# A change to a kernel

A Trainium2 kernel in Tile. Each change is traced through the code before it is run; then its result is given, and at the end why.

## The inputs

From the reference program:

~~~python
D_MODEL = 1024
BATCH = 1
SEQ = 512
DEPTH = 4
N_MIXERS = 3
D_FF = 4 * D_MODEL
Q_BLOCK = 128
ROPE_BASE = 10000.0
EPS = 1e-6
NEG_INF = -1e30
MLA_HEADS = 8
MLA_Q_RANK = 256
MLA_KV_RANK = 128
MLA_NOPE = 128
MLA_ROPE = 64
MLA_V = 128
SB_HEADS = 16
SB_HEAD_DIM = D_MODEL // SB_HEADS
RET_HEADS = 4
RET_KEY_DIM = D_MODEL // RET_HEADS
RET_VAL_DIM = 2 * D_MODEL // RET_HEADS
RET_CHUNK = 128
N_MLA_LAYERS = (DEPTH + 2) // 3
N_SB_LAYERS = (DEPTH + 1) // 3
N_RET_LAYERS = DEPTH // 3
DEPTH_2 = 1
HEAD_DIM = 64
ROPE_DIMS = HEAD_DIM // 4
ROPE_THETA = 500000.0
NORM_EPS = 1e-6
NEG_INF_2 = -1e30
NSA_HEADS = 8
NSA_KV_GROUPS = 2
NSA_Q_PER_KV = NSA_HEADS // NSA_KV_GROUPS
CMP_BLOCK = 32
CMP_STRIDE = 16
CMP_HIDDEN = 256
SLC_BLOCK = 64
SLC_TOPN = 16
FORCE_SCORE = 1e3
WIN = 512
NSA_QBLOCK = 64
DIL_PATTERNS = ((128, 1), (512, 4), (2048, 16))
DIL_GROUPS = len(DIL_PATTERNS)
DIL_HEADS_PER_GROUP = 4
DIL_WIDTH = DIL_HEADS_PER_GROUP * HEAD_DIM
DIL_BLOCK = 128
def setup_inputs(seed=0):
    out = dict(first_inputs(seed))
    for name, value in second_inputs(seed + 1).items():
        if name != "x":
            out[name + "_2"] = value
    return out
def setup_inputs(seed=0):
    import zlib
    import numpy as np
    out = dict(_drawn_inputs(seed))
    spreads = {}
    factors = {'mla_q_norm': 4.087,
     'ret_gn_g': 2.841,
     'norm1_g_2': 5.163,
     'nsa_q_norm_2': 8.0,
     'nsa_k_norm_2': 8.0,
     'cmp_pe_k_2': 8.0,
     'cmp_pe_v_2': 7.553,
     'dil_q_norm_2': 8.0,
     'dil_k_norm_2': 8.0,
     'norm2_g_2': 13.544}
    for name, (base, spread) in spreads.items():
        noise = np.random.default_rng([zlib.crc32(name.encode()), seed]).standard_normal(out[name].shape)
        drawn = base * np.exp(spread * noise) if base else spread * noise
        out[name] = __import__('jax').numpy.asarray(drawn.astype(out[name].dtype))
    for name, factor in factors.items():
        out[name] = (out[name] * factor).astype(out[name].dtype)
    return out
~~~

## The kernel

This version passes the check below. Parts that the changes do not touch are left out, as marked.

~~~python
import math
import numpy as np
import concourse.bass as bass
import concourse.tile as tile
from concourse import mybir
F32 = mybir.dt.float32
F32R = mybir.dt.float32r
BF = mybir.dt.bfloat16
I32 = mybir.dt.int32
U32 = mybir.dt.uint32
AF = mybir.ActivationFunctionType
OP = mybir.AluOpType
AX = mybir.AxisListType
PSUM = bass.MemoryType.PSUM
D = 1024
# ... lines 16 to 21 stand in the diff
TWO_PI_1 = 6.28125
TWO_PI_2 = float(np.float32(2 * math.pi - 6.28125))
TWO_PI_2 = float(np.frombuffer(np.uint32(np.float32(2 * math.pi - 6.28125).view(np.uint32) & 0xFFFFF000).tobytes(), np.float32)[0])
TWO_PI_3 = 2 * math.pi - TWO_PI_1 - TWO_PI_2
MAGIC = 12582912.0
def f32(t):
    return t.bitcast(F32)
def weave(*lists):
    items = []
    for li, l in enumerate(lists):
        for k, f in enumerate(l):
            items.append(((k + 0.5) / len(l), li, k, f))
    for it in sorted(items, key=lambda z: z[:3]):
        it[3]()
def along(*lists):
    items = []
    for li, l in enumerate(lists):
        total, at = sum(z[1] for z in l), 0.0
        for k, (f, n) in enumerate(l):
            items.append(((at + 0.5 * n) / total, li, k, f))
            at += n
    return [it[3] for it in sorted(items, key=lambda z: z[:3])]
class Net:
    def __init__(self, tc, a, out, upto=99):
        self.tc, self.nc, self.a, self.out, self.upto = tc, tc.nc, a, out, upto
        self.wx, self.wxn, self.wn, self.rn = None, 0, 0, 0
        self.wide, self.sn, self.nn, self.wtag = False, 0, 0, None
        self.sct = ["hnat"]
    def mm3(self, out, l, r, start, stop):
        mm = self.nc.tensor.matmul
        mm(out, l[0], r[0], start=start, stop=False)
        mm(out, l[0], r[1], start=False, stop=False)
        mm(out, l[1], r[0], start=False, stop=stop)
    def mm2(self, out, l, r, start, stop):
        self.nc.tensor.matmul(out, l, r[0], start=start, stop=False)
        self.nc.tensor.matmul(out, l, r[1], start=False, stop=stop)
    def join(self, dst, ps):
        self.nc.scalar.activation(dst, ps[64:128], AF.Copy)
        self.nc.vector.tensor_add(dst, ps[0:64], dst)
    def split(self, hi, lo, src, hi_eng="act", lo_eng="dve"):
        nc = self.nc
        if hi_eng == "act":
            nc.scalar.activation(hi, src, AF.Copy)
        else:
            nc.vector.tensor_copy(hi, src)
        if lo_eng == "dve":
            nc.vector.tensor_sub(lo, src, f32(hi))
        else:
            nc.gpsimd.tensor_sub(lo, src, f32(hi))
    def stage(self):
        self.sn += 1
        if self.wide and self.sn % 10 in (1, 4, 6, 9):
            return self.g.tile([128, 1024], F32, tag="mod", bufs=4, name="ug")
        if self.wide and self.sn % 10 in (2, 5, 8):
            return self.g.tile([128, 1024], F32, tag="y", bufs=4, name="uy")
        return self.g.tile([128, 1024], F32, tag="wst", bufs=3, name="wst")
    def wload(self, src, k, n, lo_eng="pool", x=None):
        nc = self.nc
        st = self.stage()
        nc.sync.dma_start(st[:, : k * n], src)
        if x is None:
            self.wn += 1
            x = self.wn % (3 + self.wxn) >= 3
        pool, bufs = (self.wx, self.wxn) if x and self.wxn else (self.g, 3)
        th, tl = ("whi", "wlo") if pool is self.g or self.wtag is None else (self.wtag, self.wtag)
        hi = pool.tile([128, 1024], F32R, tag=th, bufs=bufs if th != tl else 3, name="whi")
        lo = pool.tile([128, 1024], F32R, tag=tl, bufs=bufs if th != tl else 3, name="wlo")
        self.split(hi[:, : k * n], lo[:, : k * n], st[:, : k * n], "act", lo_eng)
        v = lambda t: t[:, : k * n].rearrange("p (k n) -> p k n", k=k)
        return v(hi), v(lo)
    def rstd(self, parts, n, d):
        e = self.nc.vector
        sm = self.g.tile([128, 4, 8], F32, tag="rs", bufs=4, name="rs")
        h, y, b, u = (sm[:, j, :n] for j in range(4))
        if len(parts) == 2:
            e.tensor_tensor(u, parts[0], parts[1], op=OP.add)
            parts = [u]
        e.tensor_scalar(h, parts[0], 0.5 / d, 0.5 * EPS, op0=OP.mult, op1=OP.add)
        e.tensor_scalar(b.bitcast(I32), h.bitcast(I32), 1, None, op0=OP.arith_shift_right)
        e.tensor_scalar(y.bitcast(I32), b.bitcast(I32), -1.0, float(0x5F3759DF - 0x400000 - 2**31), op0=OP.mult, op1=OP.add)
        for _ in range(3):
            if n == 1:
                e.tensor_scalar(b, y, y, h, op0=OP.mult, op1=OP.mult)
            else:
                e.tensor_tensor(b, y, y, op=OP.mult)
                e.tensor_tensor(b, b, h, op=OP.mult)
            e.scalar_tensor_tensor(y, b, -1.5, y, op0=OP.add, op1=OP.mult)
        return y
    def small(self, shape, tag, bufs=4, dt=F32):
        return self.g.tile(shape, dt, tag=tag, bufs=bufs, name=tag)
    def sumsq(self, src, acc, n=1024):
        j = self.g.tile([128, 512], BF, tag="junk", bufs=1, name="junk")
        self.nc.scalar.activation(j[:, :n], src, AF.Square, accum_out=acc)
    def ps(self):
        return self.pp.tile([128, 512], F32, tag="ps", bufs=2, name="ps")
    def tp(self):
        return self.pp.tile([128, 512], F32, tag="tp", bufs=2, name="tp")
    def row_bank(self):
        self.rn += 1
        return self.ps() if self.rn % 2 else self.tp()
    def acc(self):
        return self.pp.tile([128, 512], F32, tag="acc", bufs=4, name="acc")
    def transpose_into(self, src_blocks, hi, lo, bank=None):
        nc = self.nc
        p = self.acc() if bank is None else bank
        n = len(src_blocks)
        for j, s in enumerate(src_blocks):
            nc.tensor.transpose(p[:, j * 128 : (j + 1) * 128], s, self.ident)
        pv = p[:, : n * 128]
        if len(hi.shape) == 3:
            pv = pv.rearrange("p (n c) -> p n c", n=n)
        self.split(hi, lo, pv)
    def setup(self):
        nc, g, a = self.nc, self.g, self.a
        ident = g.tile([128, 128], F32, tag="ident", bufs=1, name="ident")
        nc.sync.dma_start(ident, a["ident"])
# ... lines 138 to 144 stand in the diff
        self.cond = g.tile([128, 8], F32, tag="cond", bufs=1, name="cond")
        nc.scalar.activation(self.cond, c, AF.Silu)
        fr = g.tile([128, 3], F32, tag="fr", bufs=1, name="fr")
        nc.sync.dma_start(fr, a["freqs"])
        self.freqs, self.sgn = fr, fr[:, 2:3]
    def load_x(self):
        nc, g, a = self.nc, self.g, self.a
        self.x = []
        for t in range(4):
            xt = g.tile([128, 1024], F32, tag="x%d" % t, bufs=1, name="x%d" % t)
            nc.sync.dma_start(xt, a["x"][t])
            self.x.append(xt)
        m = g.tile([128, 1024], F32, tag="hnat", bufs=2, name="mtmp")[:, :256].rearrange("p (m c) -> p m c", m=2)
        nc.sync.dma_start(m, a["masks"].rearrange("m p c -> p m c"))
        self.masks = g.tile([128, 2, 128], BF, tag="masks", bufs=1, name="masks")
        nc.vector.tensor_copy(self.masks, m)
    def rope_tables(self, col, signed):
        nc = self.nc
        cs = self.g.tile([128, 1024], F32, tag="mod", bufs=4, name="cs")
        cos, sin = cs[:, :512], cs[:, 512:]
        ia = self.g.tile([128, 1024], F32, tag="hnat", bufs=2, name="ia")
        kr = self.g.tile([128, 1024], F32, tag="hnat", bufs=2, name="kr")
        pi, ang, k, r = ia[:, :512].bitcast(I32), ia[:, 512:], kr[:, :512], kr[:, 512:]
        nc.sync.dma_start(pi, self.a["positions"].to_broadcast([128, 512]))
        nc.vector.tensor_copy(ang, pi)
        nc.vector.tensor_scalar(ang, ang, self.freqs[:, col : col + 1], None, op0=OP.mult)
        e = nc.vector
        for t, off, add in ((cos, 0.25, math.pi / 2), (sin, 0.0, 0.0)):
            e.tensor_scalar(k, ang, 1 / (2 * math.pi), off, op0=OP.mult, op1=OP.add)
            e.tensor_scalar(k, k, MAGIC, -MAGIC, op0=OP.add, op1=OP.add)
            e.scalar_tensor_tensor(r, k, -TWO_PI_1, ang, op0=OP.mult, op1=OP.add)
            e.scalar_tensor_tensor(r, k, -TWO_PI_2, r, op0=OP.mult, op1=OP.add)
            e.scalar_tensor_tensor(r, k, -TWO_PI_3, r, op0=OP.mult, op1=OP.add)
            e.tensor_scalar(r, r, add, math.pi, op0=OP.add, op1=OP.min)
            e.tensor_scalar(r, r, -math.pi, None, op0=OP.max)
            nc.scalar.activation(t, r, AF.Sin)
        if signed:
            e.tensor_scalar(sin, sin, self.sgn, None, op0=OP.mult)
        return cos, sin
    def ada(self, i, m, first=None):
        nc, g, a = self.nc, self.g, self.a
        H = [slice(0, 512), slice(512, 1024)]
        if first:
            pool, cb = first
            row = pool.tile([1, 2, 1024], F32, tag="row", bufs=2, name="row")
            nc.sync.dma_start(row[:, 0], a["ada_b"][i, m : m + 1, :])
            if m == 1:
                nc.sync.dma_start(row[:, 1], a["norm_g"][i, 0:1, :])
            ps = [self.ps() for _ in range(2)]
            for k in range(8):
                st = pool.tile([128, 1024], F32, tag="aw", bufs=8, name="aw")
                nc.sync.dma_start(st, a["ada_w"][i, m, k])
                for h in range(2):
                    if k == 0:
                        nc.tensor.matmul(ps[h], self.ones[0:1], row[:, 0, H[h]], start=True, stop=False)
                    nc.tensor.matmul(ps[h], cb[:, k], st[:, H[h]], start=False, stop=k == 7)
            out = g.tile([128, 1024], F32, tag="mod", bufs=4, name="mod")
            for h in range(2):
                if m == 1:
                    pg = self.tp()
                    nc.tensor.matmul(pg, self.ones[0:1], row[:, 1, H[h]], start=True, stop=True)
                    nc.scalar.activation(out[:, H[h]], pg, AF.Copy)
                    nc.vector.scalar_tensor_tensor(out[:, H[h]], ps[h], 1.0, out[:, H[h]], op0=OP.add, op1=OP.mult)
                else:
# ... lines 209 to 236 stand in the diff
        lo = self.g.tile([128, 8, 512], F32R, tag="hTlo", bufs=1, name="hTlo")
        return hi, lo
    def pre_norm(self, t, A, B, hT, h=None, eng=("pool", "dve", "dve")):
        nc = self.nc
        x = self.x[t]
        ss = self.small([128, 2], "ss")
        if h is None:
            h = self.g.tile([128, 1024], F32, tag="hnat", bufs=2, name="hnat")
        H = [slice(0, 512), slice(512, 1024)]
        for q in range(2):
            self.sumsq(x[:, H[q]], ss[:, q : q + 1], 512)
            (nc.gpsimd if eng[0] == "pool" else nc.vector).tensor_mul(h[:, H[q]], x[:, H[q]], A[:, H[q]])
        r = self.rstd([ss[:, 0:1], ss[:, 1:2]], 1, D)
        sl = slice(t * 128, t * 128 + 128)
        for q in range(2):
            if B is None:
                nc.vector.tensor_scalar(h[:, H[q]], h[:, H[q]], r, None, op0=OP.mult)
            else:
                nc.vector.scalar_tensor_tensor(h[:, H[q]], h[:, H[q]], r, B[:, H[q]], op0=OP.mult, op1=OP.add)
            self.transpose_into(
                [h[:, (4 * q + j) * 128 : (4 * q + j + 1) * 128] for j in range(4)],
                hT[0][:, 4 * q : 4 * q + 4, sl], hT[1][:, 4 * q : 4 * q + 4, sl], self.tp())
    def post_norm(self, t, yG, ss2):
        nc = self.nc
        r = self.rstd([ss2[:, 0:1], ss2[:, 1:2]], 1, D)
        for q in range(2):
            H = slice(q * 512, q * 512 + 512)
            nc.vector.scalar_tensor_tensor(self.x[t][:, H], yG[:, H], r, self.x[t][:, H], op0=OP.mult, op1=OP.add)
    def mm_nat(self, lhs, unit, nk, evac, tail=8, lo_eng="pool", unit_k=2):
        nu = nk // unit_k
        nt = min(tail // unit_k, nu)
        for half in range(2):
            ps = [self.acc() for _ in range(4)]
            for u in range(nu - nt):
                w = self.wload(unit(half, u), unit_k, 512, lo_eng)
                for kk in range(unit_k):
                    k = u * unit_k + kk
                    for t in range(4):
                        self.mm3(ps[t], lhs(k, t), (w[0][:, kk], w[1][:, kk]), k == 0, False)
            ws = [self.wload(unit(half, u), unit_k, 512, lo_eng, x=(u - nu + nt < self.wxn)) for u in range(nu - nt, nu)]
            for t in range(4):
                for j, u in enumerate(range(nu - nt, nu)):
                    for kk in range(unit_k):
                        k = u * unit_k + kk
                        self.mm3(ps[t], lhs(k, t), (ws[j][0][:, kk], ws[j][1][:, kk]), k == 0, k == nk - 1)
                evac(t, half, ps[t])
    def y_tile(self):
        return self.g.tile([128, 1024], F32, tag="y", bufs=4, name="y")
    def ffn(self, i, hT, G, nxt, mid):
        nc, a = self.nc, self.a
        NCH, FT = 4, 8
        with self.tc.tile_pool(name="ffn%d" % i, bufs=1) as p:
            self.wx, self.wxn = p, 3
            y = [self.y_tile() for _ in range(4)]
            ss = [self.small([128, 2], "ss2", 4) for _ in range(4)]
            gs = {}
            def act(ft, ps):
                r = p.tile([128, 512], F32, tag="r", bufs=2, name="r")
                q = p.tile([128, 512], F32, tag="q", bufs=2, name="q")
                gh = p.tile([128, 512], F32R, tag="gh", bufs=8, name="gh")
                gl = p.tile([128, 512], F32R, tag="gl", bufs=8, name="gl")
                nc.scalar.activation(r, ps, AF.Relu)
                nc.scalar.activation(gh, r, AF.Square)
                nc.vector.tensor_mul(q, r, r)
                nc.vector.tensor_sub(gl, q, f32(gh))
                gs[ft] = (gh, gl)
            def mm1(c):
                fts = list(range(c * FT, c * FT + FT))
                if c == 0:
                    ws = [self.wload(a["w1"][i, ft], 8, 128) for ft in fts[:4]]
                    pss = [self.ps(), self.ps(), self.acc(), self.acc()]
                    for hh in range(2):
                        sl = slice(hh * 256, hh * 256 + 256)
                        for w, ps in zip(ws, pss):
                            for k in range(8):
                                self.mm3(ps[:, sl], (w[0][:, k], w[1][:, k]), (hT[0][:, k, sl], hT[1][:, k, sl]), k == 0, k == 7)
                    for ft, ps in zip(fts[:4], pss):
                        act(ft, ps)
                    fts = fts[4:]
                for ft in fts:
# ... lines 317 to 321 left out
            def mm2(c):
# ... lines 323 to 328 left out
                def evac(t, half, ps):
                    sl = slice(half * 512, half * 512 + 512)
                    if c == 0:
                        nc.scalar.activation(y[t][:, sl], ps, AF.Copy)
# ... lines 333 to 348 left out
    def rope_pair(self, pool, pa, pb, cos, sin):
        nc = self.nc
        uv = self.g.tile([128, 1024], F32, tag="hnat", bufs=2, name="uv")
# ... lines 352 to 356 left out
    def pair(self, pool, tag, bufs, shape=(128, 512)):
        return (pool.tile(list(shape), F32R, tag=tag + "h", bufs=bufs, name=tag + "h"),
                pool.tile(list(shape), F32R, tag=tag + "l", bufs=bufs, name=tag + "l"))
    def mla(self, j, hT, done, mid, cs, ws):
        nc, a, tc = self.nc, self.a, self.tc
        scale = 192.0 ** -0.5
        with tc.tile_pool(name="mla%d" % j, bufs=1) as p:
            self.wx, self.wxn = p, 2
            cos, sin = cs
            gn = self.g.tile([128, 1024], F32, tag="ng", bufs=1, name="gn")
            nc.sync.dma_start(gn[:, :384], a["mla_gn"][j : j + 1, :].to_broadcast([128, 384]))
# ... lines 368 to 370 left out
            def latent(t):
                sl = slice(t * 128, t * 128 + 128)
                ps = self.acc()
# ... lines 374 to 381 left out
                ln = self.g.tile([128, 1024], F32, tag="hnat", bufs=2, name="ln")
# ... lines 383 to 404 left out
            self.split(kpe[0], kpe[1], kr)
            wk = self.wload(a["mla_kv"][j, 0], 8, 128)
            V = [[None] * 4 for _ in range(2)]
            def make_v(hf):
                wv = self.wload(a["mla_kv"][j, 1, :, hf * 512 : hf * 512 + 512], 1, 512)
                for t in range(4):
                    ps = self.acc()
# ... lines 412 to 414 left out
                    self.split(vt[:, 0], vt[:, 1], ps)
# ... lines 416 to 420 left out
            def proj(h):
                def k_():
                    KK[h] = self.pair(p, "kk", 2)
                    ps = self.acc()
                    self.mm3(ps, (wk[0][:, h], wk[1][:, h]), (lat[0][:, 2], lat[1][:, 2]), True, True)
                    self.split(KK[h][0], KK[h][1], ps)
                def q_():
                    Q[h] = self.pair(p, "qq", 2)
                    ps = self.acc()
# ... lines 430 to 433 left out
                    self.split(Q[h][0], Q[h][1], ps)
                def pe_():
                    pq = []
                    w = W[h // 4][1]
                    for s in range(2):
                        ps = self.acc()
# ... lines 440 to 445 left out
            def pe_split(h):
                PE_[h // 2] = self.pair(p, "qpe", 1)
                for e, d in enumerate(PE_[h // 2]):
                    r, o = slice(e * 64, e * 64 + 64), slice(64 - e * 64, 128 - e * 64)
                    self.split(d[r], d[o], PR[h // 2][r])
# ... lines 451 to 492 left out
    def sb(self, j, hT, done, mid):
        nc, a, tc, g = self.nc, self.a, self.tc, self.g
        scale = 64.0 ** -0.5
        with tc.tile_pool(name="sb", bufs=1) as po:
            oTf = po.tile([128, 8, 512], F32, tag="oTf", bufs=1, name="oTf")
            with tc.tile_pool(name="sbi", bufs=1) as p:
                self.wx, self.wxn = p, 1
                V, QK, PS = {}, {}, {}
                def make_v(gr):
                    V[gr] = [g.tile([128, 2, 4, 2, 64], F32R, tag="y", bufs=4, name="v") for _ in range(2)]
                    ws = [self.wload(a["sb_v"][j, gr, u], 4, 256) for u in range(2)]
                    def tok(t):
                        ps = self.acc()
# ... lines 506 to 510 left out
                        self.split(v[:, :, 0], v[:, :, 1], ps[:, :256].rearrange("p (h d) -> p h d", d=64))
                    return [lambda t=t: tok(t) for t in range(4)]
                def proj(pr, s):
                    w = self.wload(a["sb_qk"][j, s, pr], 8, 128)
                    st = {}
                    def part(q):
                        if q == 0:
                            st["ps"] = self.acc()
                        for k in range(2 * q, 2 * q + 2):
                            self.mm3(st["ps"], (w[0][:, k], w[1][:, k]), (hT[0][:, k], hT[1][:, k]), k == 0, k == 7)
                        if q == 3:
                            ps = st["ps"]
                            if s == 0:
                                QK[pr, 0] = d = self.pair(p, "qk", 2)
                                for e in range(2):
                                    r, o = slice(e * 64, e * 64 + 64), slice(64 - e * 64, 128 - e * 64)
                                    self.split(d[e][r], d[e][o], ps[r])
                            else:
# ... lines 529 to 531 left out
                                for e in range(2):
                                    r, o = slice(e * 64, e * 64 + 64), slice(64 - e * 64, 128 - e * 64)
                                    self.split(d[r, e], kl[r], ps[r])
                                    nc.scalar.activation(d[o, e], ps[r], AF.Copy)
                    return [lambda q=q: part(q) for q in range(4)]
                def rows(h):
# ... lines 538 to 540 left out
                    def row(t):
# ... lines 542 to 553 left out
                        nc.vector.tensor_tensor_scan(q[:, 0:n][:, ::-1], f[:, :n][:, ::-1], self.ones[:, 0:1].to_broadcast([128, n]), 1.0, op0=OP.mult, op1=OP.mult)
# ... lines 555 to 577 left out
    def out_proj(self, oTf, nk, unit, done, pool):
# ... lines 579 to 581 left out
        for k in range(nk):
            d = oT[k // 8]
            self.split(d[0][:, k % 8], d[1][:, k % 8], oTf[:, k], "act" if k % 2 else "dve", "dve" if k % 2 else "pool")
# ... lines 585 to 589 left out
    def ret(self, j, hT, done, mid):
        nc, a, tc, g = self.nc, self.a, self.tc, self.g
        with tc.tile_pool(name="ret", bufs=1) as po:
            oTf = po.tile([128, 16, 512], F32, tag="oTf", bufs=1, name="oTf")
            cos, sin = self.rope_tables(1, False)
            with tc.tile_pool(name="reti", bufs=1) as p:
                GD, QK, V, SD, SG = {}, {}, {}, {}, {}
                def consts(h):
                    gd = g.tile([128, 1024], F32, tag="ng", bufs=1, name="gd")
                    nc.sync.dma_start(gd[:, :512], a["ret_gn"][j, h : h + 1, :].to_broadcast([128, 512]))
                    nc.sync.dma_start(gd[:, 512:], a["decay"][h])
                    GD[h] = gd[:, :512], gd[:, 512:]
                def qk(h, s):
                    tp = []
                    def half(e):
                        w = self.wload(a["ret_qk"][j, s, h, e], 8, 128)
                        ps = self.acc()
# ... lines 607 to 609 left out
                    def rot():
                        u = g.tile([128, 1024], F32, tag="hnat", bufs=2, name="u")
                        v = g.tile([128, 1024], F32, tag="hnat", bufs=2, name="v")
# ... lines 613 to 619 left out
                        for e in range(2):
                            self.split(d[0][:, e], d[1][:, e], u[:, e * 512 : e * 512 + 512], "act", "dve")
                        QK[h, s] = d
                    return [lambda: half(0), lambda: (half(1), rot())]
                def tokens(src, use):
                    pv = [self.acc() for _ in range(4)]
# ... lines 626 to 634 left out
                def vals(h):
                    V[h] = [None] * 4
                    def use(t, ps):
                        vt = g.tile([128, 2, 512], F32R, tag="y", bufs=4, name="v")
                        self.split(vt[:, 0], vt[:, 1], ps)
# ... lines 640 to 649 left out
                def scores(h):
                    SD[h] = []
                    q, k = QK[h, 0], QK[h, 1]
                    for jj in range(4):
# ... lines 654 to 659 left out
                        sf = g.tile([128, 1024], F32, tag="hnat", bufs=2, name="sf")
                        nc.vector.tensor_mul(sf[:, :n], ps[:, 512 - n :], GD[h][1][:, :n])
                        d = self.pair(p, "sd%d" % jj, 1, (128, n))
                        self.split(d[0], d[1], sf[:, :n], "act", "pool")
                        SD[h].append(d)
                def out(h):
# ... lines 666 to 675 left out
                    def tr(t):
                        sg = SG[h][t]
                        pt = self.acc()
                        for b in range(4):
                            nc.tensor.transpose(pt[:, b * 128 : b * 128 + 128], sg[:, b * 128 : b * 128 + 128], self.ident)
                        nc.scalar.activation(oTf[:, 4 * h : 4 * h + 4, t * 128 : t * 128 + 128], pt.rearrange("p (b c) -> p b c", b=4), AF.Copy)
# ... lines 682 to 695 left out
    def softmax_row(self, p, ps, t, scale, gate=None):
# ... lines 697 to 700 left out
    def gated_row(self, e, ps, scale, gate):
# ... lines 702 to 705 left out
        nc.scalar.activation(e, ps, AF.Exp, bias=sm[:, 1:2], scale=scale, accum_out=sm[:, 2:3])
        nc.vector.reciprocal(sm[:, 3:4], sm[:, 2:3])
        act = e.shape[1] >= (ACTN if gate is None else ACTG)
        if gate is None:
            if act:
                nc.scalar.activation(e, e, AF.Copy, scale=sm[:, 3:4])
            else:
                nc.gpsimd.tensor_scalar(e, e, sm[:, 3:4], None, op0=OP.mult)
        elif act:
            nc.vector.tensor_scalar(sm[:, 3:4], sm[:, 3:4], gate, None, op0=OP.mult)
            nc.scalar.activation(e, e, AF.Copy, scale=sm[:, 3:4])
        else:
            nc.gpsimd.tensor_scalar(e, e, sm[:, 3:4], gate, op0=OP.mult, op1=OP.mult)
    def attend(self, p, P, V, ohi, olo, po=None, first=True, last=True):
        nc = self.nc
        st = {"po": [] if po is None else po}
# ... lines 722 to 726 left out
        def pv(jj):
            if not st["po"]:
                st["po"].append(self.acc())
# ... lines 730 to 734 left out
        def fin():
            if last:
# ... lines 737 to 739 left out
                else:
                    self.split(ohi, olo, o)
        return [lambda: tr(0), lambda: tr(1), lambda: (pv(0), tr(2)), lambda: (pv(1), tr(3)), lambda: pv(2), lambda: (pv(3), fin())]
    def bcast(self, src, n, tag="mod", bufs=4):
        t = self.g.tile([128, 1024], F32, tag=tag, bufs=bufs, name="bc")
        self.nc.sync.dma_start(t[:, :n], src.to_broadcast([128, n]))
        return t[:, :n]
    def scratch(self):
        self.nn += 1
        if self.nn % 2:
            tag = self.sct[self.nn // 2 % len(self.sct)]
            self.sc = self.g.tile([128, 2, 512], F32, tag=tag, bufs=2 if tag == "hnat" else 1, name="nr")
        return self.sc[:, 1 - self.nn % 2]
    def norm_rope(self, ps, n, gain, cs, np_=128):
# ... lines 754 to 764 left out
        nc.vector.tensor_tensor(V3(nat), V3(ps), r[:, :, None].to_broadcast([np_, nh, 64]), op=OP.mult)
# ... lines 766 to 769 left out
        bc = lambda s, d: s[:, None, :].to_broadcast([np_, nh, d])
# ... lines 771 to 773 left out
        nc.vector.tensor_tensor(v, A, B, op=OP.add)
        return nat
    def by_token(self, lhs, jobs, lag):
# ... lines 777 to 780 left out
        def step(j, t):
# ... lines 782 to 784 left out
            ps = self.acc()
# ... lines 786 to 793 left out
    def natural(self, lhs, units, ku, n, use):
        st = {}
        def unit(u):
            if u == 0:
                st["pv"] = [self.acc() for _ in range(4)]
# ... lines 799 to 807 left out
    def compress(self, pout, z, hT, cs, res):
        nc, a, g = self.nc, self.a, self.g
        st = {}
        fl = lambda t: t.rearrange("p b n -> p (b n)")
        def grouped():
            st["c"] = c = g.tile([128, 1024], F32, tag=("adacc", "ng")[z], bufs=1, name="c")
# ... lines 814 to 820 left out
            for g_ in range(2):
                s = slice(g_ * 64, g_ * 64 + 64)
                for hf in range(2):
                    pe = c[s, hf * 16 : hf * 16 + 16, None].to_broadcast([64, 16, 31])
                    nc.vector.tensor_tensor(X[hf * 64 : hf * 64 + 64, :, g_], v[s, :, hf : hf + 31], pe, op=OP.add)
            Xs = [g.tile([128, 1024], F32R, tag="y", bufs=4, name="Xs")[:, :992] for _ in range(2)]
            self.split(Xs[0], Xs[1], X.rearrange("p q g n -> p (q g n)"))
# ... lines 828 to 839 left out
        def turn():
# ... lines 841 to 844 left out
            self.split(fl(hs[0]), fl(hs[1]), pt[:, :124])
        def second():
# ... lines 847 to 853 left out
            if z == 1:
                res[1] = out = pout.tile([32, 2, 2, 64], F32R, tag="vc", bufs=1, name="vc")
                nc.vector.memset(f32(out), 0.0)
                self.split(out[:31, :, 0], out[:31, :, 1], po[:31, :128].rearrange("p (g d) -> p g d", g=2))
# ... lines 858 to 861 left out
            nc.sync.dma_start(gain, a["kc_gain"].to_broadcast([31, 128]))
# ... lines 863 to 866 left out
        def last():
# ... lines 868 to 875 left out
            self.split(out[0][:, :64], out[1][:, :64], pt[:, :64])
        return [grouped], [lambda u=u: hidden(u) for u in range(4)] + [turn, second, last]
    def nsa(self, hT, oT, fill, pb):
# ... lines 879 to 881 left out
        with tc.tile_pool(name="nsk", bufs=1) as pk:
            rp = pk.tile([128, 5, 32], F32, tag="rp", bufs=1, name="rp")
            nc.sync.dma_start(rp, a["rope2"][0:5].rearrange("t p c -> p t c"))
            with tc.tile_pool(name="nsa", bufs=1) as p:
# ... lines 886 to 893 left out
                def use_q(pp):
                    def use(t, ps):
# ... lines 896 to 898 left out
                        def later():
# ... lines 900 to 903 left out
                            for e, d in enumerate(qT):
                                r, o = slice(e * 64, e * 64 + 64), slice(64 - e * 64, 128 - e * 64)
                                self.split(d[r, bl, sl], d[o, bl, sl], v[r])
                        return later
                    return use
                def use_k(t, ps):
# ... lines 910 to 912 left out
                    for d in range(2):
                        nc.scalar.activation(dv[:, :, d], nat.rearrange("p (x e) -> p x e", x=4), AF.Copy)
# ... lines 915 to 923 left out
                def use_v(t, ps):
# ... lines 925 to 927 left out
                    self.split(v[:, :, 0], v[:, :, 1], ps[:, :256].rearrange("p (x d) -> p x d", d=64))
# ... lines 929 to 937 left out
                def small(h):
# ... lines 939 to 941 left out
                    bc = lambda z: z[:, :, None].to_broadcast([128, 4, 32])
                    def row(t):
# ... lines 944 to 949 left out
                        if t == 3:
# ... lines 951 to 954 left out
                            nc.vector.tensor_tensor(e, v, cm, op=OP.add)
# ... lines 956 to 962 left out
                    def use():
                        pt = self.acc()
                        for t in range(4):
                            nc.tensor.transpose(pt[:32, t * 128 : t * 128 + 128], st["e"][:, t], self.ident)
                        pc = g.tile([128, 2, 512], F32R, tag="hnat", bufs=2, name="pc")
                        pct = pc[:32, 0], pc[:32, 1]
                        self.split(pct[0], pct[1], pt[:32])
# ... lines 970 to 1008 left out
    def dil(self, hT, oT, fill):
# ... lines 1010 to 1012 left out
        with tc.tile_pool(name="dil", bufs=1) as p:
# ... lines 1014 to 1016 left out
            m = self.g.tile([128, 1024], F32, tag="hnat", bufs=2, name="m")
# ... lines 1018 to 1022 left out
            self.sct = ["hnat", "adacc", "hnat", "ng"]
            take = lambda n: [fill.pop(0) for _ in range(min(n, len(fill)))]
            for pr in range(2):
# ... lines 1026 to 1037 left out
                def use_v(b, ps):
                    V[b] = vt = g.tile([128, 8, 2, 64], F32R, tag="y", bufs=4, name="v")
                    self.split(vt[:, :6, 0], vt[:, :6, 1], ps.rearrange("p (x d) -> p x d", d=64))
                PS = {}
                def rows(hh):
                    rs = slice(hh * 64, hh * 64 + 64)
                    PS[hh] = [None] * 4
                    def row(b):
# ... lines 1046 to 1066 left out
                        nc.scalar.activation(e0, e0, AF.Copy, scale=sm[:, 7:8])
# ... lines 1068 to 1070 left out
                def out(hh, pr=pr, V=V, PS=PS):
# ... lines 1072 to 1074 left out
                    def near(c):
                        if c == 0:
                            st["po"] = self.acc()
# ... lines 1078 to 1099 left out
            self.sct = ["hnat"]
    def block2(self, hT):
        nc, a, tc, g = self.nc, self.a, self.tc, self.g
        lhs = lambda k, t: (hT[0][:, k, t * 128 : t * 128 + 128], hT[1][:, k, t * 128 : t * 128 + 128])
        with tc.tile_pool(name="b2", bufs=1) as pb, tc.tile_pool(name="b2d", bufs=1, space=bass.MemoryType.DRAM) as pd:
            Md = pd.tile([16, 128, 512], F32, tag="Md", bufs=1, name="Md")
            oTf = []
            def gate(j):
# ... lines 1108 to 1112 left out
                nc.scalar.activation(s_, ps, AF.Copy)
# ... lines 1114 to 1123 left out
            with tc.tile_pool(name="mg", bufs=1) as p:
                oT = self.pair(p, "oS", 1, (128, 6, 512))
                for k in range(6):
                    self.split(oT[0][:, k], oT[1][:, k], oTf[k // 2][:, k % 2])
                mT = self.new_hT()
                for j in range(8):
                    w = self.wload(a["up"][j], 6, 128)
                    m = []
                    for br, k0, nk in ((0, 0, 4), (1, 4, 2)):
# ... lines 1133 to 1135 left out
                        ps = self.acc()
# ... lines 1137 to 1141 left out
                    self.split(mT[0][:, j], mT[1][:, j], m[0])
# ... lines 1143 to 1157 left out
    def peer(self, hn, hT):
        nc, a, tc, g = self.nc, self.a, self.tc, self.g
        X, NT, N = 64, 128, 384
        self.wide = True
        with tc.tile_pool(name="peer", bufs=1) as p, tc.tile_pool(name="peerd", bufs=1, space=bass.MemoryType.DRAM) as pd:
# ... lines 1163 to 1166 left out
            nc.sync.dma_start(io, a["iota"].to_broadcast([128, 128]))
# ... lines 1168 to 1172 left out
            self.split(skp[0], skp[1], sk)
# ... lines 1174 to 1177 left out
            def query(h):
                w = self.wload(a["peer_wq"][h], 8, 128)
                ps = self.acc()
                for k in range(8):
                    self.mm3(ps, (w[0][:, k], w[1][:, k]), (hT[0][:, k], hT[1][:, k]), k == 0, k == 7)
                q = g.tile([128, 2, 512], F32R, tag="hnat", bufs=2, name="q")
                Q[h] = q[:, 0], q[:, 1]
                self.split(*Q[h], ps)
            def tops(h, t):
# ... lines 1187 to 1190 left out
                nc.scalar.activation(s, ps[:, :256], AF.Copy)
# ... lines 1192 to 1196 left out
                nc.vector.tensor_tensor(cand, v[:, 0, :, None].to_broadcast(B3), v[:, 1, None, :].to_broadcast(B3), op=OP.add)
                self.top16(p, cand.rearrange("p a b -> p (a b)"), sc4[:, t, h], ci4[:, t, h], 256)
            R = {}
            def decode(t):
# ... lines 1201 to 1203 left out
                def softmax():
# ... lines 1205 to 1207 left out
                    nc.vector.tensor_tensor(gt, sc, sc[:, :, 0:1].to_broadcast([128, 8, 16]), op=OP.subtract)
# ... lines 1209 to 1212 left out
                    nc.vector.tensor_tensor(gt, gt, s8[:, :, None].to_broadcast([128, 8, 16]), op=OP.mult)
# ... lines 1214 to 1222 left out
                def look(c, f):
                    hs = slice(4 * f, 4 * f + 4)
                    eq = g.tile(B4, F32, tag="ng" if f else "adacc", bufs=1, name="eq")
                    nc.vector.tensor_tensor(eq, st["r", c][:, hs, :, None].to_broadcast(B4), io[:, None, None, :16].to_broadcast(B4), op=OP.is_equal)
                    nc.vector.tensor_tensor(eq, eq, st["i"][:, hs, c, None, :].to_broadcast(B4), op=OP.mult)
                    nc.vector.reduce_sum(st["e", c][:, hs], eq, axis=AX.X)
                def fin():
                    fl = lambda z: z.rearrange("p h k -> p (h k)")
                    es, gt = (st["e", 0], st["e", 1]), st["g"]
                    if t == 0:
                        idx = p.tile([128, 128], I32, tag="idx", bufs=1, name="idx")
                        nc.vector.scalar_tensor_tensor(idx, fl(es[0]), 128.0, fl(es[1]), op0=OP.mult, op1=OP.add)
# ... lines 1235 to 1240 left out
                    nc.scalar.activation(tr.rearrange("p j c -> p (j c)"), ps[:, :384], AF.Copy)
# ... lines 1242 to 1249 left out
            def weights(t, grp):
# ... lines 1251 to 1253 left out
                oh = g.tile([128, 2, 4, 128], F32, tag="hnat", bufs=2, name="oh")
# ... lines 1255 to 1268 left out
                nc.scalar.activation(SG[0][:, :, c : c + 4].rearrange("p e t -> p t e"), ps.rearrange("p (t e) -> p t e", t=4), AF.Copy)
                if grp % 4 == 3:
                    nc.sync.dma_start(Gd[(t - 1) * 8 + grp // 4], SG[0])
            HS, W = {}, {}
            def hidden(i):
# ... lines 1274 to 1280 left out
                H = p.tile([128, N], F32, tag="H", bufs=4, name="H")
                nc.scalar.activation(H, ps[:, :N], AF.Gelu_apprx_tanh)
                if i < X:
                    nc.sync.dma_start(Hd[i], H)
                else:
                    HS[i] = H
            O, GS = {}, {}
            def ready(i):
                if i < X:
                    H = p.tile([128, N], F32, tag="H", bufs=4, name="Hb")
                    nc.sync.dma_start(H, Hd[i])
                else:
                    H = HS.pop(i)
# ... lines 1294 to 1296 left out
                h3 = H.rearrange("p (b t) -> p b t", t=16)
                nc.vector.tensor_mul(h3, h3, GS[0][:, :, i % 8])
                P = self.pair(p, "P", 3, (128, N))
                self.split(P[0], P[1], H)
                V[i] = P, self.wload(a["peer_v"][i * 128 : i * 128 + 128, :], 2, 512, "dve" if i >= X else "pool")
            V = {}
            def output(i, first, last):
                if first:
                    for t in range(3):
                        for q in range(2):
                            O[t, q] = self.acc() if t < 2 else self.ps()
# ... lines 1308 to 1312 left out
            at = p.tile([128, 128], F32, tag="at", bufs=1, name="at")
            U, LAG = {}, 3
            def gather(k):
# ... lines 1316 to 1333 left out
                else:
                    nc.vector.scalar_tensor_tensor(self.x[0], u, at[:, s : s + 1], self.x[0], op0=OP.mult, op1=OP.add)
# ... lines 1336 to 1384 left out
    def run(self):
        nc, tc, a = self.nc, self.tc, self.a
        with tc.tile_pool(name="g", bufs=1) as g, tc.tile_pool(name="pp", bufs=1, space=PSUM) as pp:
# ... lines 1388 to 1390 left out
            with tc.tile_pool(name="start", bufs=1) as p:
                cb = p.tile([128, 8, 128], F32, tag="cb", bufs=1, name="cb")
                nc.vector.tensor_tensor(cb, self.ones[:, None, :].to_broadcast([128, 8, 128]), self.cond[:, :, None].to_broadcast([128, 8, 128]), op=OP.mult)
# ... lines 1394 to 1457 left out
def _units(w, ku, nb):
    K, N = w.shape
# ... lines 1460 to 1462 left out
def _halves_swapped(w, d):
    K, N = w.shape
# ... lines 1465 to 1515 left out
def layout(inp):
# ... lines 1517 to 1522 left out
    o["ada_b"] = n["ada_b"].reshape(4, 6, 1024)
# ... lines 1524 to 1578 left out
~~~

## The check

Each version is built for the chip and then run in the instruction-level simulator with its race detector on. The run must end, and the outputs must be finite and agree with the reference within bounds. A version can fail by a data race, a semaphore race, a deadlock, NaN or inf, wrong values, a read of memory that it has not written, or a refusal by the build. The simulator fills memory that was never written with NaN and refuses most reads of bytes that still belong to an earlier tile. Tile gives a tile its slot at its first write; tiles of one tag take their slots in the order in which the code first writes them, while other ready work may be reordered; a deadlock over slots is found when the kernel is built.

## Change 1, to the kernel above

~~~diff
--- before.py
+++ after.py
@@ -16,6 +16,7 @@
 S = 512
 EPS = 1e-6
 ACTN = 128
+LOE = "pool"
 GC = 0
 ACTG = 384
 NEG = -1e30
@@ -138,7 +139,8 @@
         self.ident = ident
         self.identb = g.tile([128, 128], BF, tag="identb", bufs=1, name="identb")
         nc.vector.tensor_copy(self.identb, ident)
-        self.ones = g.tile([128, 128], F32, tag="ones", bufs=1, name="ones")
+        self.onesr = g.tile([128, 128], F32R, tag="ones", bufs=1, name="ones")
+        self.ones = f32(self.onesr)
         nc.vector.memset(self.ones, 1.0)
         c = g.tile([128, 1024], F32, tag="hnat", bufs=2, name="c")[:, :8]
         nc.sync.dma_start(c, a["c"])
@@ -209,28 +211,30 @@
                     nc.scalar.activation(out[:, H[h]], ps[h], AF.Copy)
             return out
         acc = g.tile([128, 1024], F32, tag="adacc", bufs=1, name="adacc")
+        b = g.tile([128, 1024], F32, tag="hnat", bufs=2, name="adb")
+        nc.sync.dma_start(b, a["ada_b"][i, m : m + 1, :].to_broadcast([128, 1024]))
+        nc.vector.tensor_scalar(acc, b, 1 / 128, None, op0=OP.mult)
         for k in range(8):
             st = g.tile([128, 1024], F32, tag="wst", bufs=3, name="wst")
             nc.sync.dma_start(st, a["ada_w"][i, m, k])
-            if k == 0:
-                nc.vector.tensor_scalar(acc, st, self.cond[:, 0:1], None, op0=OP.mult)
-            else:
-                nc.vector.scalar_tensor_tensor(acc, st, self.cond[:, k : k + 1], acc, op0=OP.mult, op1=OP.add)
-        b = g.tile([128, 1024], F32, tag="hnat", bufs=2, name="adb")
-        nc.sync.dma_start(b, a["ada_b"][i, m : m + 1, :].to_broadcast([128, 1024]))
+            nc.vector.scalar_tensor_tensor(acc, st, self.cond[:, k : k + 1], acc, op0=OP.mult, op1=OP.add)
         out = g.tile([128, 1024], F32, tag="mod", bufs=4, name="mod")
         gi = {1: 0, 2: 1, 4: 2, 5: 3}.get(m)
         if gi is not None:
             ng = g.tile([128, 1024], F32, tag="ng", bufs=1, name="ng")
             nc.sync.dma_start(ng, a["norm_g"][i, gi : gi + 1, :].to_broadcast([128, 1024]))
         for h in range(2):
+            z = g.tile([128, 2, 512], F32R, tag="hnat", bufs=2, name="adz")
+            self.split(z[:, 0], z[:, 1], acc[:, H[h]], "act", LOE)
             p = self.ps()
-            nc.tensor.matmul(p, self.ones, acc[:, H[h]], start=True, stop=True)
-            nc.vector.tensor_add(out[:, H[h]], p, b[:, H[h]])
-        if m in (1, 4):
-            nc.vector.scalar_tensor_tensor(out, out, 1.0, ng, op0=OP.add, op1=OP.mult)
-        elif m in (2, 5):
-            nc.gpsimd.tensor_mul(out, out, ng)
+            for e in range(2):
+                nc.tensor.matmul(p, self.onesr, z[:, e], start=e == 0, stop=e == 1)
+            if m in (1, 4):
+                nc.vector.scalar_tensor_tensor(out[:, H[h]], p, 1.0, ng[:, H[h]], op0=OP.add, op1=OP.mult)
+            elif m in (2, 5):
+                nc.vector.tensor_mul(out[:, H[h]], p, ng[:, H[h]])
+            else:
+                nc.scalar.activation(out[:, H[h]], p, AF.Copy)
         return out
     def new_hT(self):
         hi = self.g.tile([128, 8, 512], F32R, tag="hThi", bufs=1, name="hThi")
~~~

### Trace

1. The hunks in order.
 - Constants: adds `LOE = "pool"`.
 - `setup`: tile `ones` (tag `ones`, [128,128]) becomes F32R under `self.onesr`; `self.ones` becomes its F32 view.
 - `ada`, general path, first part: `b` (tag `hnat`, 2 slots) is loaded at the start. `acc` (tag `adacc`, 1 slot) is seeded with `b / 128`. The k loop becomes one accumulating instruction.
 - `ada`, second part: per half, a new F32R tile `z` [128,2,512] in `hnat`, a split, and two matmuls into one `ps` bank. Evacuation now goes straight from PSUM, and the later full-width instructions and the bias add are removed.

2. `LOE` and the split call. `self.split(z[:, 0], z[:, 1], acc[:, H[h]], "act", LOE)` binds `hi_eng="act"`, `lo_eng="pool"`. Since "pool" is not "dve", the branch taken is `nc.gpsimd.tensor_sub(lo, src, f32(hi))`. Its operands are `acc`, `z[:,0]` and `z[:,1]`, all in SBUF. GpSimd cannot touch PSUM, and none of these is in PSUM. All three have shape [128,512]. This closes.

3. Who writes `ones` before it is read? `self.ones = f32(self.onesr)` comes before `nc.vector.memset(self.ones, 1.0)`, so the memset writes all 128×128 words of the tile through the view. `self.onesr` names the same bytes, and the matmul in `ada` reads them after `setup`. Tile tracks accesses by tile, so the dependency exists under either name.

4. Do the old readers of `self.ones` still work on a view? `self.ones[0:1]` feeds F32 matmuls against `row`, also F32, so no dtype mix arises in the first path. `self.ones[:, None, :].to_broadcast(...)` and `self.ones[:, 0:1].to_broadcast(...)` index an F32 access pattern. Indexing with None on derived patterns is used elsewhere, as in `s[:, None, :]`. Shape and dtype are unchanged for each reader.

5. Could the build refuse an F32R matmul operand written by a memset through an F32 view? Value 1.0 needs no rounding in a shorter mantissa. The compress code writes a tile the same way: `out = pout.tile([32, 2, 2, 64], F32R, ...)`, then `nc.vector.memset(f32(out), 0.0)`, and then `self.split` covers only rows 0 to 30. Row 31 keeps the memset's word. The consumer of that tile is in left-out lines, so this is support and not proof. The Trainium skill does not say that the producer must have a given dtype. A small doubt remains here.

6. The bias arithmetic. `b` is the bias row repeated on 128 partitions. `acc = b * (1/128)` is exact scaling by a power of two. Trip k=0 gives `acc = st0*cond0 + b/128`; k=3 adds `st3*cond3`; k=7 adds the last. The ones matmul sums 128 partitions: 128 × b/128 = b, plus the full contraction over 8×128 rows. Every output row therefore holds the projection plus bias, as before.

7. Is `acc` initialised on the first trip? The removed `k == 0` branch was the initial write. Now `tensor_scalar(acc, b, 1 / 128, None, op0=OP.mult)` covers all 1024 columns before `scalar_tensor_tensor` reads them, and `b` is filled by a DMA whose completion Tile waits for. No unwritten byte is read.

8. Slots of `hnat`. One call writes first `b`, then `z` for h=0, then `z` for h=1. With slots A and B free: `b` takes A and is last read by the seed instruction. `z0` takes B and is last read by its second matmul. `z1` takes A, whose release depends only on the seed. If a caller holds one slot, the three tiles pass through the other in turn: `b` is released before `z0` needs it, and `z0` is released after its two matmuls, which need only a `ps` bank. If a caller held both, the old `b` would also have had to wait inside the same whole call. Each tile is [128,1024] words or 4096 bytes, so the tag does not grow.

9. Does moving `b` before `acc` close a cycle with `adacc`? `acc` gets its single slot at the seed write, which waits for `b`. `b` waits only for an earlier `hnat` user to finish, and nothing in that chain waits for this new `acc`. The `wst` loads use three slots, each released by its accumulate instruction. The next call's `acc` waits for the four split reads of this one, two per half. No cycle appears.

10. PSUM. Each half takes one `ps()` tile of 512 fp32, exactly one 2 KiB bank. Trip e=0 has start=True and stop=False; e=1 has start=False and stop=True. The first clears the written bits and overwrites; the second adds to all 512 columns on all 128 partitions. The Trainium skill's PSUM page describes this chain. No other group opens in that bank, and the evacuation waits for the second matmul as a reader of the tile. The two halves use both `ps` slots, the same number as before.

11. Matmul operands. Stationary `self.onesr` is F32R [128,128]; moving `z[:, e]` is F32R [128,512], contiguous. Dtypes match, N=512 is allowed, and both start at partition 0.

12. Evacuation by m. For m=1 or 4, `(p + 1.0) * ng` equals the old `(p + b + 1) * ng`, since b is already inside p. For m=2 or 5, `tensor_mul(out, p, ng)` moves from GpSimd to Vector, which matters because `p` is in PSUM; Vector may read one tensor input from PSUM and does so. For m=0 or 3 the ScalarE copy is taken. `gi` defines `ng` for exactly 1, 2, 4 and 5, so no undefined name is reached. Both halves cover all 1024 columns of `out`.

13. Precision. Does F32R lose the modulation? `z[:,0]` holds the rounded `acc`, and `z[:,1]` holds the remainder `acc - hi`, itself rounded. Multiplying by 1.0 adds no loss, and the sum is fp32. This is the same two-part scheme as `mm2`, with one exact factor. The remaining error is the rounding of the remainder, far below that of `hi` alone. The bias moves ahead of the sum, which changes only rounding order.

14. Added instructions and neighbours. Vector writes `acc`, then ScalarE and GpSimd read it; ScalarE writes `z[:,0]` before GpSimd reads it; GpSimd writes `z[:,1]` before TensorE reads it. All are accesses of tracked tiles, so Tile generates the waits. No manual semaphore is involved.

15. Weighing. No failure has been followed to its end. The riskiest access is the F32R matmul reading `self.onesr`, written through `self.ones`. Its bytes are closed by `nc.vector.memset(self.ones, 1.0)`, and its acceptance by the builder is supported by the similar memset in `compress`. Next comes the reuse of `hnat`, closed by the early last read of `b`. The forecast is a pass, with a build refusal as the main alternative.

Verdict before the run: it passes the check (chance of passing: 85 in 100).

### Result

The version deadlocked.

~~~text
DeadlockException: Deadlock detected!
Tile ng_11419 (needed by I-11420, InstDMACopy from kernel.py::225) is waiting for a slot of tag 'ng' (without tag= or offset=, a tile's tag is its name) of pool 'g' (bufs=1); all of that tag's slots are held by gd_11003.
Tile ps_11435 (needed by I-11436, InstMatmult from kernel.py::53) is waiting for a slot of tag 'ps' (without tag= or offset=, a tile's tag is its name) of pool 'pp' (bufs=2); all of that tag's slots are held by ps_11424, ps_11431.
Tile whi_12000 (needed by I-12002, InstActivation from kernel.py::65) is waiting for a slot of tag 'whi' (without tag= or offset=, a tile's tag is its name) of pool 'g' (bufs=3); all of that tag's slots are held by whi_11866, whi_11930, whi_11994.
Tile wst_12276 (needed by I-12277, InstDMACopy from kernel.py::82) is waiting for a slot of tag 'wst' (without tag= or offset=, a tile's tag is its name) of pool 'g' (bufs=3); all of that tag's slots are held by wst_11998, wst_12100, wst_12106.
If the tiles on a line above must be live at the same time, raise bufs= for their tag or give some of them another tag.
  line 1579, in kernel: with tile.TileContext(nc) as tc:
~~~

## Trying a fix

The first two lines of the message hold the cycle. Counting tiles and instructions from `ng_11419` in `ada`, `ps_11424` and `ps_11431` are its two halves' banks. Their evacuations, I-11427 and I-11434, now read `ng`. That tile's DMA, I-11420, waits for `gd_11003`, allocated by `consts` in `ret`. Its remaining readers likely lie behind the work that needs `ps_11435`, first written by line 53 in `mm3`. That tile waits for the two banks. The `whi` and `wst` lines show later work queued up. The old add read `p` and `b` only, so the banks were freed while `ng` waited. The change set the fault off by fusing `ng` into the PSUM evacuation. One repair is to free both banks without `ng`. Copying to `out` and applying `ng` afterwards needs no further slot. The path under `first` allocates no `ng` tile.

~~~diff
--- before.py
+++ after.py
@@ -230,10 +230,9 @@
             for e in range(2):
                 nc.tensor.matmul(p, self.onesr, z[:, e], start=e == 0, stop=e == 1)
-            if m in (1, 4):
-                nc.vector.scalar_tensor_tensor(out[:, H[h]], p, 1.0, ng[:, H[h]], op0=OP.add, op1=OP.mult)
-            elif m in (2, 5):
-                nc.vector.tensor_mul(out[:, H[h]], p, ng[:, H[h]])
-            else:
-                nc.scalar.activation(out[:, H[h]], p, AF.Copy)
+            nc.scalar.activation(out[:, H[h]], p, AF.Copy)
+        if m in (1, 4):
+            nc.vector.scalar_tensor_tensor(out, out, 1.0, ng, op0=OP.add, op1=OP.mult)
+        elif m in (2, 5):
+            nc.gpsimd.tensor_mul(out, out, ng)
         return out
     def new_hT(self):
~~~

Each bank is now released by a ScalarE copy that needs only `out` and the two matmuls, so work behind `ps_11435` can proceed until `gd_11003` is released. Only `out`, in `mod`, waits for `ng`, as in the passing version. The bias, the split and the F32R matmuls stay. No tile is added. The main risk is a hidden second deadlock over `hnat`, since the seed now needs `b` and each half needs `z`. A pass is the likelier outcome. Chance of passing: 86 in 100.

The patched version passed the check.

The run confirms that freeing both banks without `ng` removes the deadlock, and that the `hnat` risk did not come true under this check; it was not run on a chip. The place of the reader of `gd` in the ring remains a guess at left-out lines. The patch cures the fault. It gives up the fused evacuation, and keeps the folded bias and the F32R matmuls. A tag of its own for `gd` is another place, untried and at a cost in space.

## Why change 1 failed

The rule comes from the message: a tile waits while all slots of its tag are held. A PSUM bank is therefore held until every operand of its evacuation has arrived, including one whose tile still waits for a slot.

The kernel before the change also shared tag `ng` between `ada` and `consts`. `tensor_add(out[:, H[h]], p, b[:, H[h]])` protected it, because it emptied `p` before anything read `ng`.

On a chip. The build stops while the instructions are being ordered, so no program exists and nothing reaches a chip.

The trace in hindsight. Step 12 went wrong by omission. It checked that the fused evacuations give the right values and may read PSUM, and never asked when `ng` becomes available. Step 10 said "the same number as before" of the `ps` slots: the count is right, but the holding time had changed. Step 9 looked at `adacc`, `hnat` and `wst`, then concluded "No cycle appears", which is false for the version. Step 15 ranked `onesr` and the reuse of `hnat` as the risks and left out `ng` and `ps`.

The printed code had the warning: `consts` allocates `gd` with `tag="ng", bufs=1`, `scores` reads it later, `ret` takes a `mid` argument, and `ps()` has `bufs=2`. Where `ada` is called around `ret` is not printed, so the lines show the exposed dependency and not the whole ring.

The step 5 doubt about `onesr` and the step 8 question about `hnat` are not faults under this check: the patched version keeps both and passed.

To carry over. When a PSUM evacuation is fused with a second operand, check that operand's tag and slots: the bank is now held until it arrives, so find every other tile of that tag and ask whether its last reader can be behind work that needs the bank.
